# A change to a kernel

A Trainium2 kernel in raw Bass. Each change is traced through the code before it is run; then its result is given, and at the end why.

## The inputs

From the reference program:

~~~python
D_MODEL = 1024
BATCH = 1
SEQ = 256
DEPTH = 1
DEC_BATCH = 8
DEC_SEQ = 16
PAST_LEN = 512
CHUNK = 64
Q_BLOCK = 128
TOK_BLOCK = 128
EPS = 1e-6
H_A = 8
KVH_A = 2
GRP_A = H_A // KVH_A
DH_A = 64
H_IDX = 8
D_IDX = 64
TOPK_MAX = 256
H_B = 4
DK_B = 64
DV_B = 128
ROT_BASE = 10000.0
W_A = H_A * DH_A
W_B = H_B * DV_B
D_MIX = W_A + W_B
SPLIT_SIZES = (H_A * DH_A, KVH_A * DH_A, KVH_A * DH_A, H_IDX * D_IDX, D_IDX, H_IDX,
               H_B * DK_B, H_B * DK_B, H_B * DV_B, W_B)
D_IN = H_A * DH_A + 2 * KVH_A * DH_A + H_IDX * D_IDX + D_IDX + H_IDX + 2 * H_B * DK_B + H_B * DV_B + W_B
N_KEYS = 128
N_EXPERTS = N_KEYS * N_KEYS
PEER_HEADS = 8
PEER_TOPK = 16
D_PKEY = 256
D_PHALF = D_PKEY // 2
kernel_name = 'hybrid_dsa_retention_peer_stream_step'
_drawn_inputs = setup_inputs
def setup_inputs(seed: int = 0) -> dict:
    key = jax.random.key(seed)
    ks = jax.random.split(key, 16)
    def nrm(k, shape, s):
        return jax.random.normal(k, shape, jnp.float32) * s
    return {
        'x_prompt': nrm(ks[0], (BATCH, SEQ, D_MODEL), 1.0),
        'x_sample': nrm(ks[1], (DEC_BATCH, DEC_SEQ, D_MODEL), 1.0),
        'cache_attn_k': nrm(ks[2], (DEPTH, DEC_BATCH, PAST_LEN, KVH_A, DH_A), 1.0),
        'cache_attn_v': nrm(ks[3], (DEPTH, DEC_BATCH, PAST_LEN, KVH_A, DH_A), 1.0),
        'cache_idx_k': nrm(ks[4], (DEPTH, DEC_BATCH, PAST_LEN, D_IDX), 1.0),
        'state_retention': nrm(ks[5], (DEPTH, DEC_BATCH, H_B, DK_B, DV_B), 0.5),
        'ln1_g': 1.0 + nrm(ks[6], (DEPTH, D_MODEL), 0.02),
        'w_in': nrm(ks[7], (DEPTH, D_MODEL, D_IN), D_MODEL ** -0.5),
        'w_out': nrm(ks[8], (DEPTH, D_MIX, D_MODEL), D_MIX ** -0.5),
        'ln2_g': 1.0 + nrm(ks[9], (DEPTH, D_MODEL), 0.02),
        'peer_w_query': nrm(ks[10], (DEPTH, D_MODEL, PEER_HEADS * D_PKEY), D_MODEL ** -0.5),
        'peer_keys1': nrm(ks[11], (DEPTH, N_KEYS, D_PHALF), D_PHALF ** -0.5),
        'peer_keys2': nrm(ks[12], (DEPTH, N_KEYS, D_PHALF), D_PHALF ** -0.5),
        'peer_u': nrm(ks[13], (DEPTH, N_EXPERTS, D_MODEL), D_MODEL ** -0.5),
        'peer_v': nrm(ks[14], (DEPTH, N_EXPERTS, D_MODEL), PEER_HEADS ** -0.5),
        'ln_final_g': 1.0 + nrm(ks[15], (D_MODEL,), 0.02),
    }
def setup_inputs(seed=0):
    import zlib
    import numpy as np
    out = dict(_drawn_inputs(seed))
    spreads = {}
    factors = {}
    for name, (base, spread) in spreads.items():
        noise = np.random.default_rng([zlib.crc32(name.encode()), seed]).standard_normal(out[name].shape)
        drawn = base * np.exp(spread * noise) if base else spread * noise
        out[name] = jnp.asarray(drawn.astype(out[name].dtype))
    for name, factor in factors.items():
        out[name] = (out[name] * factor).astype(out[name].dtype)
    return out
~~~

## The kernel

This version passes the check below. Parts that the changes do not touch are left out, as marked.

~~~python
from contextlib import ExitStack
import numpy as np
import concourse.bass as bass
from concourse import mybir
F32 = mybir.dt.float32
BF16 = mybir.dt.bfloat16
U32 = mybir.dt.uint32
ALU = mybir.AluOpType
ACT = mybir.ActivationFunctionType
AX = mybir.AxisListType
P = 128
D = 1024
KC = D // P
TILES = 3
NTOK = TILES * P
STREAMS, STEPS, PAST = 8, 16, 512
HA, KVH, GRP, DH = 8, 2, 4, 64
HI = 8
HB, DK, DV = 4, 64, 128
# ... lines 20 to 23 left out
HP, KP, NK = 8, 16, 128
UNITS = TILES * HP
# ... lines 26 to 28 left out
RING = 2
# ... lines 30 to 33 left out
LG = [float(np.log(np.float32(1.0) - np.float32(2.0) ** np.float32(-5.0 - h))) for h in range(HB)]
def constants():
# ... lines 36 to 44 left out
    own = (t[:, None] // STEPS == np.arange(STREAMS)[None, :])
    kds = own[:, :, None] * np.exp((STEPS - 1 - t % STEPS)[:, None, None] * lg)
# ... lines 47 to 62 left out
    c["ident"] = np.eye(P)
    c["pair"] = (t[:, None] % 64 == t[None, :] % 64)
    return {k: np.ascontiguousarray(v, dtype=np.float32) for k, v in c.items()}
def build(nc, a, o):
    with ExitStack() as ctx:
# ... lines 68 to 72 left out
        ident = sb("ident", [P, P])
# ... lines 74 to 76 left out
        keysT = sb("keysT", [P, 2, NK])
        ids = sb("ids", [P, RING * KP], U32)
# ... lines 79 to 99 left out
        ps = ctx.enter_context(nc.psum_tensor("ps", [P, 8, 512], F32))
# ... lines 101 to 116 left out
        B = wtf[:, SLOT:3 * SLOT]
        C = wtf[:, 3 * SLOT:4 * SLOT]
# ... lines 119 to 159 left out
        vb = {0: vb0, 1: at(B, 7552, 512), 2: at(C, 0, 512)}
# ... lines 161 to 206 left out
        flat = [at(work, 3712 + i * 2 * KP, 2 * KP).rearrange("p (e k) -> p e k", e=2) for i in range(2)]
# ... lines 208 to 214 left out
        half_id = at(work, 3840, 32).rearrange("p (e k) -> p e k", e=2)
# ... lines 216 to 238 left out
        w_in = {n: sem("w_" + n) for n in ("kv", "qi", "qa", "vb", "qkb", "gb", "out0", "out1", "out2", "out3")}
# ... lines 240 to 268 left out
        q_twice, qz_zero, qz_set, qz_used, kz_set = (sem(n) for n in ("q_twice", "qz_zero", "qz_set", "qz_used", "kz_set"))
# ... lines 270 to 272 left out
        q_ps, q_sb, sc2_ps, topped, best_set, gexp, chosen, spread_ps, picked = (sem(n) for n in (
            "q_ps", "q_sb", "sc2_ps", "topped", "best_set", "gexp", "chosen", "spread_ps", "picked"))
# ... lines 275 to 277 left out
        chain = sem("dve_chain")
# ... lines 279 to 289 left out
        AHEAD, HURRIED, FAST = (1, 2, 15, 16), (2, 3, 7, 8, 11, 12, 16), (2, 3, 16, 17, 18)
# ... lines 291 to 303 left out
        def spread_psum(u):
            return ps[:, 5 if u else 4, 256:256 + 2 * KP]
        def own(u):
            return slice(u % RING * KP, (u % RING + 1) * KP)
        class Clock:
            now = -1
            def until(self, n):
                while self.now < n:
                    yield
# ... lines 313 to 318 left out
        def _(sp):
            sp.dma_start(x[:, 0, :], a["x"][0]).then_inc(x_in[0], 16)
            sp.dma_start(g1b, a["ln1_g"].partition_broadcast(P)).then_inc(g1_in, 16)
            sp.dma_start(ident[:], a["ident"]).then_inc(ident_in, 16)
# ... lines 323 to 330 left out
            for i, name in ((4, "qkb"), (3, "vb"), (5, "gb")):
# ... lines 332 to 336 left out
            def load_q(k):
                if k == 1:
                    sp.wait_ge(qa_ps, 3)
                elif 0 < k < 7:
                    sp.wait_ge(q_ps, [u for u in range(UNITS) if q_load(u) < k][-1] + 1)
# ... lines 342 to 410 left out
        def _(pool):
            def take_rstd(n):
                pool.wait_ge(msd, n + 1)
                pool.tensor_tensor(rstd[:, n:n + 1], ms[:, n:n + 1], half4[:, 0:1], ALU.pow).then_inc(rsd, 1)
            def group_rstd(t):
                pool.wait_ge(o_var, t + 1)
                pool.tensor_tensor(rstd4[:], veps[:], half4[:], ALU.pow).then_inc(o_rstd, 1)
            pool.memset(euler[:], float(np.e))
            pool.memset(half4[:], -0.5).then_inc(half_set, 1)
            pool.wait_ge(half_set, 1)
            for n in range(TILES):
                take_rstd(n)
            pool.wait_ge(kv_ps, TILES)
            pool.memset(wz, 0.0).then_inc(wz_zero, 1)
            group_rstd(0)
            pool.wait_ge(wout, 2)
            pool.memset(wz, 0.0).then_inc(wz_zero, 1)
            take_rstd(H2_STAT[0])
            def gate_exp(u):
                pool.wait_ge(best_set, u + 1)
                pool.tensor_tensor(ebest[:, u % 2, :], euler[:, 0:1].broadcast_to([P, KP]), below[:], ALU.pow).then_inc(gexp, 1)
            gate_exp(0)
            gates_after = {gate_after(u): u for u in range(1, UNITS)}
# ... lines 434 to 440 stand in the diff
                    pool.wait_ge(q_ps, 2)
                if SWITCH + G <= n < SWITCH + WIDE:
                    pool.wait_ge(wout, 2 * TILES)
                elif n >= G:
                    pool.wait_ge(acc, before // 2 + 1)
                pool.indirect_dma_start(row[s], None, a["uv"], bass.IndirectOffsetOnAxis(
                    ap=ids[:, own(n // KP).start + n % KP:own(n // KP).start + n % KP + 1], axis=0)).then_inc(landed[s], 16)
            def gather_last():
                first = UNITS * KP - 4
                pool.wait_ge(last_set, 1)
                half = [bass.IndirectOffsetOnAxis(ap=last_ids[:, j:j + 1], axis=0) for j in range(4)]
                quarter = bass.IndirectOffsetOnAxis(ap=last_ids[:, 4:5], axis=0)
                halves = a["uv"].rearrange("n (i d) -> (n i) d", i=2)
                quarters = a["uv"].rearrange("n (i d) -> (n i) d", i=4)
                for j in range(4):
                    s, _, before = ring(first + j)
                    pool.wait_ge(acc, before // 2 + 1)
                    pool.indirect_dma_start(row[s][:, 0:D], None, halves, half[j]).then_inc(landed[s], 16)
                for j in range(3):
                    s = ring(first + j)[0]
                    pool.indirect_dma_start(row[s][:, D:2 * D], None, halves, half[j], element_offset=D).then_inc(v_landed[j // 2], 16)
                for e in range(2):
                    s = ring(first + 3)[0]
                    pool.indirect_dma_start(row[s][:, D + e * 512:D + (e + 1) * 512], None, quarters, quarter,
                                            element_offset=D + e * 512).then_inc(v_landed[1 + e], 16)
            for n in range(UNITS * KP):
                if n < UNITS * KP - 4:
                    gather(n)
                elif n == UNITS * KP - 4:
# ... lines 470 to 479 left out
                if n == 103:
                    pool.wait_ge(same_set, 1)
                    pool.wait_ge(summed, OWN + 2)
                    pool.tensor_tensor(dmask_s, dmask_b[:, :, 0:P], same.rearrange("p (h i) -> p h i", h=1).broadcast_to([P, HB, P]),
                                       ALU.mult).then_inc(dmask_set, 1)
# ... lines 485 to 500 left out
        def _(pe):
            def mm(out, lhsT, rhs, start=True, stop=True):
                return nc.tensor.matmul(out, lhsT, rhs, start=start, stop=stop)
            def tr(out, in_, k=P):
                return nc.tensor.transpose(out, in_, ident[0:k, 0:k])
# ... lines 506 to 575 left out
            pe.wait_ge(w_in["qkb"], 16)
# ... lines 577 to 586 left out
            pe.wait_ge(w_in["vb"], 16)
# ... lines 588 to 672 left out
                pe.wait_ge(gained, e + 1)
                for c in range(4 * e, 4 * e + 4):
                    last = tr(ps[:, 3 * e, (c % 4) * P:(c % 4 + 1) * P], h2[:, c * P:(c + 1) * P])
                if e:
                    last.then_inc(h2t_ps, 1)
            def h2_t(t):
                pe.wait_ge(hready, TILES + t + 1)
                if t == 1:
                    pe.wait_ge(gb_sb, 3)
                    pe.wait_ge(mt_sb, 2)
                if t == 2:
                    pe.wait_ge(pv_sb, ATT[2] + STREAMS)
                for c in range(KC):
                    last = tr(ps[:, 3 * (c // 4), (c % 4) * P:(c % 4 + 1) * P], h2[:, c * P:(c + 1) * P])
                last.then_inc(h2t_ps, 1)
            def query_part(u, part):
                t, h = divmod(u, HP)
                if part == 0:
                    if h == 0:
                        pe.wait_ge(h2t_act, t + 1)
                        pe.wait_ge(h2t_dve, t + 1)
                    if u == 0:
                        pe.wait_ge(x1_done, 2)
# ... lines 696 to 702 stand in the diff
                    elif k == MOVED:
                        pe.wait_ge(q_moved, 4)
                    else:
                        pe.wait_ge(q_in[max(0, k - 6)], 16 * (k + 1 if k < 7 else 1))
                e, c0 = part // 4, part % 4 * 2
                for c in (c0, c0 + 1):
                    cols = slice(h % 2 * 256, h % 2 * 256 + 256)
                    head = held_q(h % 2, c) if q_load(u) == HELD else moved_q(c)[:, cols] if q_load(u) == MOVED else w_q(q_load(u))[:, c, cols]
                    last = mm(q_psum[:, e * P:(e + 1) * P], head[:, e * P:(e + 1) * P], h2T[:, c, :], c == 0, c == KC - 1)
                if part == 7:
                    last.then_inc(q_ps, 1)
            def query(u):
                for part in range(8):
                    query_part(u, part)
            def query_scores(u):
                if u == 0:
                    pe.wait_ge(keys_in, 32)
# ... lines 720 to 735 stand in the diff
                    for q in range(2):
                        last = mm(spread_psum(u)[64 * q:64 * q + 64, j * KP:(j + 1) * KP], ident[:, r],
                                  flat[u % 2].rearrange("p e (c q) -> p e q c", q=2)[:, :, q, :])
                last.then_inc(spread_ps, 1)
            def y_start(t):
                if t == 1:
                    pe.wait_ge(y_read, 1)
                if t == 2:
                    pe.wait_ge(h2r_set, 8)
                pe.wait_ge(x1_done, 2 * t + 2)
                for e in range(2):
                    last = mm(ps[:, Y_BANK[t] + e, :], ident[:], x[:, t, e * 512:(e + 1) * 512], t > 0, False)
                last.then_inc(y_init, 1)
            def add_experts(n, stop=False):
                pe.wait_ge(diagd, n + 2)
                for e in range(2):
                    if n == UNITS * KP - 4 and e == 0:
                        pe.wait_ge(v_landed[0], 32)
                    if n == UNITS * KP - 2:
                        if e == 1:
                            last.then_inc(y_half, 1)
                        pe.wait_ge(v_landed[1 + e], 16 if e else 32)
                    for j in range(2):
                        s = ring(n + j)[0]
                        last = mm(ps[64 * j:64 * j + 64, Y_BANK[n // (HP * KP)] + e, :], diag[s], row[s][:, D + e * 512:D + (e + 1) * 512], n == 0, stop)
                last.then_inc(acc, 1)
                if UNITS * KP - 12 <= n < UNITS * KP - 4:
                    for i in range(13 if n == UNITS * KP - 6 else 5):
                        mm(ps[:, 6, :], ident_bf[:], ident_bf[:].rearrange("p (g t) -> p g t", g=1).broadcast_to([P, 4, P]))
            mm(ps[:, 2, 0:P], e8[64:64 + HI, :], kiw[64:64 + HI, P:2 * P]).then_inc(w_ps, 1)
            h2_t0(0)
            index_queries(1, 6, 0, 3)
            h2_t0(1)
            index_queries(1, 6, 3, 7)
            query(0)
            index_queries(1, 6, 7, 9)
            query_scores(0)
            index_queries(1, 6, 9, 32)
            pe.wait_ge(gb_sb, 1)
            index_queries(2, 7, 0, 4)
            pe.wait_ge(qi_sb, 2)
            pe.wait_ge(wz_set, 2)
            dots_1(0)
# ... lines 779 to 785 stand in the diff
            sums_1(3)
            index_queries(2, 7, 4, 32)
            query(1)
            later_qa(0)
            query_scores(1)
            pe.wait_ge(qi_sb, 3)
            add_experts(0)
            later_qa(1)
            add_experts(2)
            pe.wait_ge(scored, 2)
            later_qa(2)
            later_qa(3)
            add_experts(4)
            clock = Clock()
            until = clock.until
            def next_queries():
                for u in range(2, UNITS):
                    yield from until(q_at(u))
                    for part in range(8):
                        query_part(u, part)
                        if part == 7 or part == 3 and u > 3 or part % 2 and u not in HURRIED:
                            yield
            def next_scores():
                for u in range(2, UNITS):
                    yield from until(scores_at(u))
                    query_scores(u)
            def next_spreads():
# ... lines 813 to 825 stand in the diff
                    if start == 32:
                        pe.wait_ge(pv_sb, 3)
                    if start == 36:
                        pe.wait_ge(vb_sb, 2)
                    if start == 42:
                        pe.wait_ge(vb_sb, 3)
                    if start == 48:
                        pe.wait_ge(gb_sb, 2)
                    natural(t, w, bank, 512, 0, 3)
                    yield
                    natural(t, w, bank, 512, 3, 6)
                    yield
                    natural(t, w, bank, 512, 6, 8).then_inc(s, 1)
            def prob_t1(c):
                pe.wait_ge(pscaled, ATT[1] + c + 1)
                if c == 1:
                    pe.wait_ge(expd, 3)
                for half, bank in enumerate((1, 2) if c == 0 else (0, 2)):
                    for j in range(4):
                        last = tr(ps[:, bank, j * P:(j + 1) * P], prob1[:, c, j, half * P:(half + 1) * P])
                    last.then_inc(pt_ps, 1)
            def values_1(c):
                pe.wait_ge(pt_sb, PT[1] + 2 * c + 2)
# ... lines 849 to 853 left out
            def retention_1():
# ... lines 855 to 870 left out
                for h in range(HB):
                    mm(ps[:, 0, h * P:(h + 1) * P], am1[:, h, P:2 * P], vb0[:, h * P:(h + 1) * P], True, False)
                    last = mm(ps[:, 0, h * P:(h + 1) * P], am1[:, h, 0:P], vb[1][:, h * P:(h + 1) * P], False, True)
# ... lines 874 to 876 left out
                for q in range(2):
                    for t in range(2):
                        kdn = kdn1 if t else kdn0
                        last = mm(ps[:, 1, q * 256:(q + 1) * 256], kdn[:, 2 * q:2 * q + 2, :],
                                  vb[t][:, q * 256:(q + 1) * 256], t == 0, t == 1)
# ... lines 882 to 905 left out
            def retention_2():
# ... lines 907 to 927 left out
                for h in range(HB):
                    mm(ps[:, 0, h * P:(h + 1) * P], am2[:, h, :], vb[2][:, h * P:(h + 1) * P], True, False)
# ... lines 930 to 935 left out
            def states_2():
                pe.wait_ge(kz_set, 4)
                pe.wait_ge(part_sb, 2)
                for q in range(4):
                    for h in range(HB):
                        last = mm(ps[:, q, h * P:(h + 1) * P], kz[q][:, h, :, :], vb[2][:, h * P:(h + 1) * P])
# ... lines 942 to 1026 left out
                    yield from until(70 if b == 4 else 56 + 3 * b)
                    if b > 0:
                        sums_2(b - 2)
                        sums_2(b - 1)
                    dots_2(b)
                    dots_2(b + 1)
                yield from until(80)
                sums_2(6)
                sums_2(7)
                yield from until(84)
                own_dots_2()
                yield from until(88)
                own_sums_2()
            def background():
                yield from attention_1()
                yield from retention_1()
                yield from until(56)
                yield from later_out(1, 3)
            def later_background():
                yield from until(78)
                h2_t(1)
                yield from until(94)
                pe.wait_ge(ret_in, 16)
                pe.wait_ge(relued, OWN + 2)
# ... lines 1051 to 1057 stand in the diff
                yield
                yield from retention_out_2(1)
                yield from until(138)
                yield from states_2()
                for b in range(STREAMS):
                    yield from until(ATT2 + 6 * b)
                    scores_2(b)
                    if b > 0:
                        prob_t2(b - 1)
                        yield from until(ATT2 + 6 * b + 4)
                        values_2(b - 1)
                yield from until(ATT2 + 6 * STREAMS)
                prob_t2(STREAMS - 1)
                yield from until(ATT2 + 6 * STREAMS + 4)
                values_2(STREAMS - 1)
                yield from until(ATT2 + 54)
                yield from later_out(2, 8)
                yield from until(ATT2 + 68)
                h2_t(2)
                yield from until(ATT2 + 74)
                pe.wait_ge(h2t_act, 3)
                pe.wait_ge(h2t_dve, 3)
                twice(2, 0, 0)
                twice(2, 1, 1)
# ... lines 1082 to 1092 left out
            for n in range(0, UNITS * KP, 2):
# ... lines 1094 to 1099 left out
        def _(act):
# ... lines 1101 to 1152 left out
            def square(n, src, scratch):
                A(scratch, src, ACT.Square, accum_out=sumsq[:, n:n + 1]).then_inc(sqd, 1)
# ... lines 1155 to 1161 left out
            def take_q(u):
# ... lines 1163 to 1165 left out
                copy(qT[:, u % 2, :, :], q_psum.rearrange("p (e t) -> p e t", e=2)).then_inc(q_sb, 1)
# ... lines 1167 to 1186 left out
            def exps_1(c):
                act.wait_ge(smax, ATT[1] + c + 1)
                banks = ((1, 2), (0, 3))[c]
                for j in range(4):
                    ins = A(prob1[:, c, j, :], ps[:, banks[j // 2], j % 2 * 256:(j % 2 + 1) * 256], ACT.Exp,
                            bias=negmax[:, 4 * c + j:4 * c + j + 1], scale=DH ** -0.5, accum_out=esum[:, 4 * c + j:4 * c + j + 1])
                ins.then_inc(expd, 1)
# ... lines 1194 to 1206 left out
            def weigh(n):
# ... lines 1208 to 1211 left out
                g = own(n // KP).start + n % KP
# ... lines 1213 to 1215 left out
            def next_queries():
                for u in range(2, UNITS):
                    yield from until(take_at(u))
                    take_q(u)
            def natural():
                for start, dst, t, bank, s, done, func in ((34, vb, 1, 3, vb_ps, vb_sb, ACT.Copy), (39, vb, 2, 2, vb_ps, vb_sb, ACT.Copy),
# ... lines 1222 to 1237 left out
                act.wait_ge(summed, CACHE + STREAMS)
                A(relu2[:, b, :], ps[:, 3 * b, :], ACT.Relu).then_inc(relued, 1)
            def relu_2(b):
                act.wait_ge(dots, CACHE + b + 1)
                if b >= 2:
                    act.wait_ge(summed, CACHE + b - 1)
                A(relu2[:, b % 2, :], ps[:, 3 * (b % 2), :], ACT.Relu).then_inc(relued, 1)
            def exp_2(b):
                act.wait_ge(smax, ATT[2] + b + 1)
                if b >= 2:
                    act.wait_ge(pt_ps, PT[2] + b - 1)
                A(prob2[:, b % 2, :], psf[:, 0:640], ACT.Exp, bias=negmax[:, 0:1], scale=DH ** -0.5,
                  accum_out=esum[:, 0:1]).then_inc(expd, 1)
            def prob_t2(b):
                act.wait_ge(pt_ps, PT[2] + b + 1)
                if b >= 1:
                    act.wait_ge(pv_ps, ATT[2] + b)
                copy(probT2, psf[:, 1024:1024 + 640]).then_inc(pt_sb, 1)
            def values_2(b):
                act.wait_ge(pv_ps, ATT[2] + b + 1)
                for k in range(KVH):
                    r = slice(64 * k, 64 * k + 64)
                    ins = copy(mixT[r, 0:GRP, b * STEPS:(b + 1) * STEPS],
# ... lines 1261 to 1269 stand in the diff
                yield from until(25)
                values_1(0)
                prob_t1(1)
                yield from until(28)
                values_1(1)
                yield from until(31)
                act.wait_ge(rt_ps, 2)
                copy(rT1, bank4(0)).then_inc(rt_sb, 1)
                yield from until(44)
                act.wait_ge(sp_ps, 1)
                for e in range(2):
                    ins = copy(snp[64 * e:64 * e + 64, :, :], ps[64 * e:64 * e + 64, 1, :].rearrange(
                        "p (q e v) -> p q e v", q=2, e=2)[:, :, e, :])
                    ins.then_inc(sp_sb, 1)
                yield from until(53)
                mix_take(1)
                for b in range(STREAMS):
                    if b == 6:
                        yield from until(73)
                        act.wait_ge(x1_done, 4)
                        square(H2_STAT[1], x[:, 1, :], h2)
                    yield from until(59 + 6 * (b // 2) + b % 2 + (2 if b in (4, 5) else 0))
                    relu_2(b)
# ... lines 1293 to 1297 left out
                yield
                own_relu_2(1)
                for i in range(1, 4):
                    yield from until(87 + 4 * i)
                    twice(1, i, 1)
                yield from until(97)
                act.wait_ge(qmask_ps, 1)
                copy(at(B, 3712, 512), ps[:, 3, :]).then_inc(qmask_set, 1)
                yield from until(100)
                act.wait_ge(rotated, 3)
                act.wait_ge(summed, CACHE + STREAMS)
                for b in range(2):
                    copy(rotq2[:, :, b, :, :], rot[2][:, 0:HB, :, :]).then_inc(q_twice, 1)
                yield from until(105)
                act.wait_ge(rt_ps, 3)
                copy(qTd, bank4(0)).then_inc(rt_sb, 1)
                act.wait_ge(rt_ps, 4)
                copy(kTs, ps[:, 1, 0:256].rearrange("p (s t) -> p s t", s=2)).then_inc(rt_sb, 1)
                yield from until(118)
                act.wait_ge(qz_used, HB)
                act.wait_ge(rotated, 3)
                for q in range(4):
                    for e in range(2):
                        for h in range(HB):
# ... lines 1322 to 1331 stand in the diff
                    act.wait_ge(ret_out, e + 1)
                    act.wait_ge(sp_out, 16)
                    copy(out_part2[e], ps[:, 1 + e, :]).then_inc(part_sb, 1)
                    for part in (2 * e, 2 * e + 1):
                        yield
                        if part == 0:
                            act.wait_ge(q_in[0], 16 * 5)
                        for c in (2 * part, 2 * part + 1):
                            ins = copy(moved_q(c), w_q(4)[:, c, :])
                        ins.then_inc(q_moved, 1)
                yield from until(147)
                act.wait_ge(qzb_zero, 1)
                for k in range(KVH):
                    r = slice(64 * k, 64 * k + 64)
                    copy(qzb[r, :, k, :, :], qaT[2][r, :, :].rearrange("p g (b t) -> p b g t", b=STREAMS)).then_inc(qzb_set, 1)
                    yield
                copy(selb, ident_bf[:].rearrange("p (b a t) -> p b a t", b=STREAMS, a=1).broadcast_to(
                    [P, STREAMS, 8, STEPS])).then_inc(sel_set, 1)
                for b in range(STREAMS):
                    yield from until(ATT2 + 5 + 6 * b)
                    exp_2(b)
                    if b > 0:
                        yield from until(ATT2 + 7 + 6 * b)
# ... lines 1355 to 1396 left out
            for n in range(UNITS * KP):
# ... lines 1398 to 1408 left out
            act.wait_ge(acc, UNITS * KP // 2)
# ... lines 1410 to 1420 left out
        def _(dve):
            V = nc.vector
            count = {}
            def then(ins, s=chain):
                key = s.name
                count[key] = count.get(key, 0) + 1
                ins.then_inc(s, 1)
                dve.wait_ge(s, count[key])
            def across(ins, s=chain):
                key = s.name
                count[key] = n = count.get(key, 0) + 1
# ... lines 1432 to 1436 left out
            def mean_square(n):
                dve.wait_ge(sqd, n + 1)
                then(V.tensor_scalar(ms[:, n:n + 1], sumsq[:, n:n + 1], 1.0 / D, EPS, ALU.mult, ALU.add), msd)
            def normed(out, n, t, gain, s):
                dve.wait_ge(rsd, n + 1)
                then(V.scalar_tensor_tensor(out, x[:, t, :], rstd[:, n:n + 1], gain, ALU.mult, ALU.mult), s)
            def set_weights(dst, c0=0, bank=2):
                then(V.tensor_tensor(
                    dst.rearrange("p (g s) -> p g s", s=144)[:, :, 0:STEPS],
                    ps[:, bank, c0:c0 + P].rearrange("p (g s) -> p g s", g=8),
                    m16[:].rearrange("p (a s) -> p a s", a=1).broadcast_to([P, 8, STEPS]), ALU.mult), wz_set)
# ... lines 1448 to 1457 left out
            def set_bias(bias, score):
                then(V.tensor_scalar(bias, score, -3.36e38, OFF, ALU.is_gt, ALU.mult), biased)
            def row_max(step, src, c, w):
                dve.wait_ge(sc_ps, step + 1)
                for i, part in enumerate(src):
                    m = w // len(src)
# ... lines 1464 to 1467 left out
                yield from across(V.tensor_scalar(negmax[:, c:c + w], rowmax[:, c:c + w], -(DH ** -0.5), None, ALU.mult), smax)
            def scale_probs(step, prob, c, w):
# ... lines 1470 to 1472 left out
                yield from across(V.tensor_tensor(prob, prob, resum[:, c:c + w].rearrange("p (j a) -> p j a", a=1).broadcast_to(shape),
                                                  ALU.mult), pscaled)
            def rotate(t, bank, cs, scratch):
                dve.wait_ge(qk_ps, t + 1)
                src = ps[:, bank, :].rearrange("p (q h e d) -> p q h e d", q=2, h=HB, e=2)
                dst = rot[t].rearrange("p (q h) e d -> p q h e d", q=2)
                prod = scratch.rearrange("p (e i h d) -> p e i h d", e=2, i=2, h=HB)
                for q in range(2):
                    for e in range(2):
                        for i in range(2):
                            tab = cs[:, i, q:q + 1, :].broadcast_to([P, HB, DK // 2])
                            ins = V.tensor_tensor(prod[:, e, i, :, :], src[:, q, :, e, :], tab, ALU.mult)
                    then(ins)
                    V.tensor_tensor(dst[:, q, :, 0, :], prod[:, 0, 0, :, :], prod[:, 1, 1, :, :], ALU.subtract)
                    ins = V.tensor_tensor(dst[:, q, :, 1, :], prod[:, 0, 1, :, :], prod[:, 1, 0, :, :], ALU.add)
                    then(ins, rotated if q else chain)
                    if q == 0:
                        yield
            def decayed(out, t):
                then(V.tensor_tensor(out, rot[t][:, HB:2 * HB, :, :].rearrange("p h e d -> p h (e d)"),
                                     kd[:, t * HB:(t + 1) * HB].rearrange("p (h a) -> p h a", a=1).broadcast_to([P, HB, DK]),
                                     ALU.mult), kdec)
            def o_stats(t, bank):
# ... lines 1496 to 1501 left out
                then(V.tensor_scalar(veps[:], mv[:, :, 1], EPS, None, ALU.add), o_var)
            def o_normed(t, bank):
                dve.wait_ge(o_rstd, t + 1)
                for h in range(HB):
                    ins = V.tensor_scalar(mixnat[t][:, h * P:(h + 1) * P], ps[:, bank, h * P:(h + 1) * P],
                                          mv[:, h, 0:1], rstd4[:, h:h + 1], ALU.subtract, ALU.mult)
                then(ins)
                dve.wait_ge(gb_sb, t + 1)
                then(V.tensor_tensor(mixnat[t], mixnat[t], gs[t], ALU.mult), o_norm)
            def add_mix(t, e):
                dve.wait_ge(wout, 2 * t + e + 1)
                if t > 0:
                    dve.wait_ge(x_in[t], 32)
                half = x[:, t, e * 512:(e + 1) * 512]
                then(V.tensor_tensor(half, ps[:, (4 + e, 1, 1 + e)[t], :], half, ALU.add), x1_done if t < 2 else chain)
                if t == 2:
                    dve.wait_ge(part_sb, 2)
                    then(V.tensor_tensor(half, half, out_part2[e], ALU.add), x1_done)
            def h2_take(t):
                dve.wait_ge(h2t_ps, t + 1)
                if t == 0:
                    dve.wait_ge(sqd, H2_STAT[0] + 1)
                if t > 0:
                    dve.wait_ge(q_ps, t * HP)
                then(V.tensor_copy(h2T[:, 4:8, :], bank4(3)), h2t_dve)
            def top16_halves(u):
                dve.wait_ge(sc2_ps, u + 1)
# ... lines 1529 to 1535 stand in the diff
                    ins = V.match_replace(out=rest[e], in_to_replace=top[:, e, 0:8], in_values=s[e], imm_value=TAKEN)
                yield from across(ins)
                for e in range(2):
                    ins = V.max(out=top[:, e, 8:16], in_=rest[e])
                yield from across(ins)
                for e in range(2):
                    ins = V.max_index(topi[:, e, 0:8], top[:, e, 0:8], s[e])
                yield from across(ins, topped)
                for e in range(2):
                    if u >= 1 and e == 1:
                        dve.wait_ge(gexp, u)
                    ins = V.max_index(topi[:, e, 8:16], top[:, e, 8:16], rest[e])
                yield from across(ins)
            def top16_pairs(u):
                then(V.tensor_copy(topf, topi))
                c4 = cand.rearrange("p (i j) -> p i j", i=KP)
                yield from across(V.tensor_tensor(c4, top[:, 0, :].rearrange("p (i a) -> p i a", a=1).broadcast_to([P, KP, KP]),
                                                  top[:, 1:2, :].broadcast_to([P, KP, KP]), ALU.add))
                then(V.max(out=best[:, 0:8], in_=cand))
                yield from across(V.match_replace(out=cand2, in_to_replace=best[:, 0:8], in_values=cand, imm_value=TAKEN))
                then(V.max(out=best[:, 8:16], in_=cand2))
                if u < HP:
                    ins = V.tensor_scalar(below[:], best, best[:, 0:1], rstd[:, H2_STAT[0]:H2_STAT[0] + 1],
                                          ALU.subtract, ALU.mult)
                else:
                    ins = V.tensor_scalar(below[:], best, best[:, 0:1], None, ALU.subtract)
                yield from across(ins, best_set)
                V.max_index(besti[:, 0:8], best[:, 0:8], cand)
                yield from across(V.max_index(besti[:, 8:16], best[:, 8:16], cand2))
            def top16_ids(u):
                V.tensor_scalar(rank[:, 0, :], besti, 4, None, ALU.logical_shift_right)
                then(V.tensor_scalar(rank[:, 1, :], besti, 15, None, ALU.bitwise_and))
                yield from across(V.tensor_copy(rankf, rank))
                yield from across(V.tensor_tensor(hot, rankf.rearrange("p e (k a) -> p e k a", a=1).broadcast_to([P, 2, KP, KP]),
                                                  iota[:].rearrange("p (e a r) -> p e a r", e=1, a=1).broadcast_to([P, 2, KP, KP]),
                                                  ALU.is_equal))
# ... lines 1572 to 1593 stand in the diff
            def top16(u):
                yield from top16_halves(u)
                yield from top16_pairs(u)
                yield from top16_ids(u)
            def whole(steps):
                for _ in steps:
                    pass
            def first_norm(t):
                mean_square(t)
                if t == 0:
                    dve.wait_ge(g1_in, 16)
                normed(hnat[:, t % 2, :], t, t, g1b, hready)
            def first_take(t):
                dve.wait_ge(ht_ps, t + 1)
                dst = hT12[:, 4:8, (t - 1) * P:t * P] if t else hT0[:, 4:8, :]
                then(V.tensor_copy(dst, bank4(2 * (t % 2) + 1)), ht_dve)
            then(V.memset(ident_bf[:], 0.0), blank)
            first_norm(0)
            first_take(0)
            first_norm(1)
            first_norm(2)
            first_take(1)
            first_take(2)
            dve.wait_ge(warmed, 1)
            dve.wait_ge(ident_in, 16)
            then(V.tensor_copy(ident_bf[:], ident[:]))
# ... lines 1620 to 1630 left out
            then(V.tensor_tensor(score0, ps[:, 3, 0:P], bar[:, 0:P], ALU.add), scored)
# ... lines 1632 to 1639 left out
            for e in range(2):
                ins = V.tensor_tensor(am0[:, e::2, :], ps[:, 3 + e, 0:2 * P].rearrange("p (h i) -> p h i", h=2),
                                      dmask_a[:, e::2, 0:P], ALU.mult)
# ... lines 1643 to 1648 left out
            for e in range(2):
                add_mix(0, e)
                half = slice(e * 512, (e + 1) * 512)
                then(V.tensor_tensor(h2[:, half], x[:, 0, half], g2b[:, half], ALU.mult), gained)
# ... lines 1653 to 1655 left out
            then(V.tensor_scalar(h2, h2, rstd[:, H2_STAT[0]:H2_STAT[0] + 1], None, ALU.mult), hready)
# ... lines 1657 to 1663 left out
            then(V.tensor_tensor(score1[:, P:2 * P], ps[:, 3, P:2 * P], bar[:, 0:P], ALU.add), scored)
# ... lines 1665 to 1669 left out
            def next_top16():
# ... lines 1671 to 1674 left out
                for u in range(2, UNITS):
# ... lines 1676 to 1679 left out
            def next_spreads():
                for u in range(1, UNITS):
# ... lines 1682 to 1695 left out
            def retention_1():
# ... lines 1697 to 1702 left out
                for e in range(2):
                    ins = V.tensor_tensor(am1[:, e::2, :], ps[:, e, :].rearrange("p (h i) -> p h i", h=2),
                                          dmask_b[:, e::2, :], ALU.mult)
# ... lines 1706 to 1730 left out
            def retention_2():
                yield from until(107)
                dve.wait_ge(qz_zero, 1)
                dve.wait_ge(qmask_set, 1)
                dve.wait_ge(dmask_set, 1)
                dve.wait_ge(rt_sb, 3)
                def set_qz(h):
                    if h >= 2:
                        dve.wait_ge(qz_used, h - 1)
                    then(V.tensor_tensor(qz[:, h % 2, :].rearrange("p (q n) -> p q n", q=4)[:, :, 0:2 * STEPS],
                                         qTd[:, h, :].rearrange("p (q n) -> p q n", q=4),
                                         qmask[:, h, :].rearrange("p (q n) -> p q n", q=4), ALU.mult), qz_set)
                set_qz(0)
                set_qz(1)
                yield from until(110)
                dve.wait_ge(s_ps, 3)
                for e in range(2):
                    ins = V.tensor_tensor(am2[:, e::2, :], ps[:, 2 + e, 0:2 * P].rearrange("p (h i) -> p h i", h=2),
                                          dmask_s[:, e::2, :], ALU.mult)
                then(ins, s_masked)
                yield from until(114)
                set_qz(2)
                set_qz(3)
# ... lines 1754 to 1760 stand in the diff
                for h in range(HB):
                    V.scalar_tensor_tensor(s0[:, :, h, :], s0[:, :, h, :], float(np.exp(STEPS * LG[h])),
                                           ps[:, 0:4, h * P:(h + 1) * P], ALU.mult, ALU.add).then_inc(ss_sb, 1)
                    if h == 1:
                        yield
            def index_2():
                yield from until(83)
                dve.wait_ge(summed, CACHE + STREAMS)
                then(V.tensor_copy(score2[:, 0:512], ps[:, 2, :]), scored)
                yield from until(92)
                dve.wait_ge(summed, OWN + 2)
                then(V.tensor_tensor(score2[:, 512:640], ps[:, 2, 0:P], bar[:, P:2 * P], ALU.add), scored)
                yield
                for r in range(0, TOPK[2], 8):
                    if r == 72:
                        yield from until(129)
                    if r == 120:
                        yield from until(145)
                    for part in range(2):
                        yield from score_round(score2, r, TOPK[2], part)
                set_bias(bias2, score2)
            def attend_2():
                for b in range(STREAMS):
# ... lines 1784 to 1816 left out
            for n in range(UNITS * KP):
# ... lines 1818 to 1821 left out
                elif n % (HP * KP) == 0:
                    dve.wait_ge(h2r_set, 4 * t)
                dve.wait_ge(landed[s], count_landed * 16)
                V.tensor_tensor_reduce(row[s][:, 0:D], row[s][:, 0:D], h2r[t][:, n % 2, :], 1.0, 0.0, ALU.mult, ALU.add,
# ... lines 1826 to 1829 left out
            then(V.tensor_scalar(half_sum[:], sumsq[:, 0:1], EPS, None, ALU.add), half_ms)
            then(V.tensor_tensor(x[:, 2, 0:512], ps[:, 0, :], gfb[:, 0:512], ALU.mult), gained)
            dve.wait_ge(sqd, Y_STAT[2] + 1)
            then(V.tensor_scalar(ms[:, last], sumsq[:, last], half_sum[:], None, ALU.add))
            dve.wait_ge(rooted, 1)
            then(V.reciprocal(rgsum[:], root[:]))
            then(V.scalar_tensor_tensor(gsum[:], ms[:, last], rgsum[:], rgsum[:], ALU.mult, ALU.mult))
            then(V.tensor_scalar(gsum[:], gsum[:], -0.5, 1.5, ALU.mult, ALU.add))
            then(V.tensor_tensor(rstd[:, last], rgsum[:], gsum[:], ALU.mult), rsd_dve)
            then(V.scalar_tensor_tensor(x[:, 2, 512:D], ps[:, 1, :], rstd[:, last], gfb[:, 512:D], ALU.mult, ALU.mult), y_out)
# ... lines 1840 to 1874 left out
    ins = {k: nc.dram_tensor(f"in_{k}", v.shape, mybir.dt.from_np(v.dtype), kind="ExternalInput").ap()
           for k, v in arrays.items()}
# ... lines 1877 to 1890 left out
~~~

## The check

Each version is built for the chip and then run in the instruction-level simulator with its race detector on. The run must end, and the outputs must be finite and agree with the reference within bounds. A version can fail by a data race, a semaphore race, a deadlock, NaN or inf, wrong values, a read of memory that it has not written, or a refusal by the build. The simulator fills memory that was never written with NaN and refuses most reads of bytes that still belong to an earlier tile.

## Change 1, to the kernel above

~~~diff
--- before.py
+++ after.py
@@ -434,7 +434,7 @@
             def gather(n):
                 s, _, before = ring(n)
                 if n % KP == 0:
-                    pool.wait_ge(picked, n // KP + 1)
+                    pool.wait_ge(picked, n // KP + 2 if n else 1)
                 if n == 4:
                     pool.wait_ge(qi_ps, 3)
                 if n == 6:
@@ -696,7 +696,7 @@
                     if u >= 1:
                         pe.wait_ge(q_sb, u)
                     if u == 1:
-                        pe.wait_ge(picked, 1)
+                        pe.wait_ge(picked, 2)
                     k = q_load(u)
                     if k == HELD:
                         pe.wait_ge(q_held, 5)
@@ -720,16 +720,23 @@
                 if u >= 1:
                     pe.wait_ge(topped, u)
                 if u >= 2:
-                    pe.wait_ge(picked, u if u - 1 in AHEAD else u - 1)
+                    pe.wait_ge(picked, u + 1 if u - 1 in AHEAD else u)
                 pe.wait_ge(q_sb, u + 1)
                 for e in range(2):
                     last = mm(sc_psum[:, e * P:(e + 1) * P], qT[:, u % 2, e, :], keysT[:, e, :])
                 last.then_inc(sc2_ps, 1)
+            def spread_first():
+                pe.wait_ge(q_sb, 1)
+                for k in range(2):
+                    pe.wait_ge(chosen, k + 1)
+                    for j in range(2):
+                        for q in range(2):
+                            last = mm(spread_psum(0)[64 * q:64 * q + 64, j * KP + k * 8:j * KP + k * 8 + 8], ident[:, 64 * j:64 * j + 64],
+                                      flat[0].rearrange("p e (c q) -> p e q c", q=2)[:, k, q, :])
+                    last.then_inc(spread_ps, 1)
             def spread_out(u):
-                pe.wait_ge(chosen, u + 1)
-                if u == 0:
-                    pe.wait_ge(q_sb, 1)
-                elif u not in AHEAD:
+                pe.wait_ge(chosen, u + 2)
+                if u not in AHEAD:
                     pe.wait_ge(topped, min(u + 2, UNITS))
                 for j in range(2):
                     r = slice(64 * j, 64 * j + 64)
@@ -779,7 +786,7 @@
             dots_1(1)
             dots_1(2)
             sums_1(0)
-            spread_out(0)
+            spread_first()
             dots_1(3)
             sums_1(1)
             sums_1(2)
@@ -813,13 +820,13 @@
                 for u in range(1, UNITS):
                     yield from until(spread_at(u))
                     spread_out(u)
-            PROJECTIONS = ((18, "qkb", 1, 3), (26, "vb", 1, 3), (32, "vb", 2, 2),
+            PROJECTIONS = ((16, "qkb", 1, 3), (26, "vb", 1, 3), (32, "vb", 2, 2),
                            (36, "gb", 1, 3), (42, "qkb", 2, 2), (48, "gb", 2, 3))
             def projections():
                 for start, name, t, bank in PROJECTIONS:
                     yield from until(start)
                     w, s = {"qkb": (w_qkb, qk_ps), "vb": (w_vb, vb_ps), "gb": (w_gb, gb_ps)}[name]
-                    if start == 18:
+                    if start == 16:
                         pe.wait_ge(expd, 3)
                     if start == 26:
                         pe.wait_ge(rotated, 2)
@@ -1051,7 +1058,7 @@
                 mm(ps[:, 3, :], qtab[:, 0:P], qtab[:, P:P + 512]).then_inc(qmask_ps, 1)
                 yield from until(102)
                 yield from retention_2()
-                yield from until(124)
+                yield from until(126)
                 mix_t(2)
                 yield from until(128)
                 yield from retention_out_2(0)
@@ -1261,9 +1268,9 @@
                                ps[r, 3, P + k * 64:P + (k + 1) * 64].rearrange("p (g t) -> p g t", g=GRP))
                 ins.then_inc(pv_sb, 1)
             def background():
+                yield from until(13)
+                exps_1(0)
                 yield from until(15)
-                exps_1(0)
-                yield
                 exps_1(1)
                 yield from until(22)
                 prob_t1(0)
@@ -1322,10 +1329,10 @@
                             col = (2 + 2 * q + e) * HB + h
                             ins = A(kz[q][:, h, e, :], rot[2][:, HB + h, :, :].rearrange("p e d -> p (e d)"), ACT.Copy,
                                     scale=kd[:, col:col + 1])
-                        if e == 0 or q == 3:
-                            yield
-                    ins.then_inc(kz_set, 1)
-                yield from until(126)
+                        if e == 1:
+                            ins.then_inc(kz_set, 1)
+                        yield
+                yield from until(128)
                 mix_take(2)
                 for e in range(2):
                     yield from until(132 + 4 * e)
@@ -1529,7 +1536,7 @@
                 s = [sc_psum[:, e * P:(e + 1) * P] for e in range(2)]
                 for e in range(2):
                     if u >= 1 and e == 1:
-                        dve.wait_ge(chosen, u)
+                        dve.wait_ge(chosen, u + 1)
                     ins = V.max(out=top[:, e, 0:8], in_=s[e])
                 yield from across(ins)
                 for e in range(2):
@@ -1572,22 +1579,25 @@
                 yield from across(V.tensor_tensor(hot, hot, topf.rearrange("p e (a r) -> p e a r", a=1).broadcast_to([P, 2, KP, KP]),
                                                   ALU.mult))
                 yield from across(V.tensor_reduce(half_id, hot, AX.X, ALU.add))
-                V.scalar_tensor_tensor(flat[u % 2][:, 0, :], half_id[:, 0, :], float(NK), half_id[:, 1, :], ALU.mult, ALU.add).then_inc(chain, 1)
-                count[chain.name] += 1
+                V.scalar_tensor_tensor(flat[u % 2][:, 0, :], half_id[:, 0, :], float(NK), half_id[:, 1, :], ALU.mult, ALU.add).then_inc(chain if u else chosen, 1)
+                if u:
+                    count[chain.name] += 1
                 dve.wait_ge(gexp, u + 1)
                 then(V.tensor_reduce(gsum[:], ebest[:, u % 2, :], AX.X, ALU.add))
                 then(V.reciprocal(rgsum[:], gsum[:]))
                 V.tensor_scalar(flat[u % 2][:, 1, :], ebest[:, u % 2, :], rgsum[:], None, ALU.mult).then_inc(chosen, 1)
                 yield
             def spread_take(u):
-                dve.wait_ge(spread_ps, u + 1)
+                dve.wait_ge(spread_ps, u + 2 if u else 1)
                 src = spread_psum(u).rearrange("p (j e c) -> p e c j", j=2, e=2)
-                V.tensor_copy(ids[:, own(u)].rearrange("p (c j) -> p c j", j=2), src[:, 0, :, :])
-                if u >= 1:
-                    dve.wait_ge(picked, u)
+                ins = V.tensor_copy(ids[:, own(u)].rearrange("p (c j) -> p c j", j=2), src[:, 0, :, :])
+                if u == 0:
+                    ins.then_inc(picked, 1)
+                    dve.wait_ge(spread_ps, 2)
+                dve.wait_ge(picked, u + 1)
                 V.tensor_copy(gates[:, own(u)].rearrange("p (c j) -> p c j", j=2), src[:, 1, :, :]).then_inc(picked, 1)
                 if u == UNITS - 1:
-                    dve.wait_ge(picked, UNITS)
+                    dve.wait_ge(picked, UNITS + 1)
                     four = ids[:, own(u).start + KP - 4:own(u).start + KP]
                     V.tensor_scalar(last_ids[:, 0:4], four, 1, None, ALU.logical_shift_left)
                     then(V.tensor_scalar(last_ids[:, 4:5], four[:, 3:4], 2, None, ALU.logical_shift_left), last_set)
@@ -1754,7 +1764,7 @@
                 yield from until(118)
                 dve.wait_ge(qz_used, HB)
                 o_stats(2, 0)
-                yield from until(121)
+                yield from until(123)
                 o_normed(2, 0)
                 yield from until(143)
                 dve.wait_ge(ss_ps, 1)
~~~

### Trace

1. The hunks, in order.
 - Pool `gather`: the first gather of unit u>0 waits `picked` u+2, and n=0 waits 1.
 - PE `query_part`: u=1 waits `picked` 2.
 - PE `query_scores`: both `picked` counts rise by one.
 - PE `spread_first` is new: bank 4, columns 256..287, reads `flat[0]`, waits `chosen` 1 and 2, increments `spread_ps` twice. `spread_out` now waits `chosen` u+2.
 - The call `spread_out(0)` becomes `spread_first()`.
 - `PROJECTIONS` "qkb" for tile 1 moves from 18 to 16 (bank 3). `mix_t(2)` moves from 124 to 126.
 - ACT: `exps_1(0)` moves to 13; `kz_set` is incremented inside the e loop with 8 yields; `mix_take(2)` moves to 128.
 - DVE: `top16_halves` waits `chosen` u+1; `top16_ids` gives `chosen` an extra increment at u=0; `spread_take` gives `picked` an extra one and reads bank 4 in two parts; `o_normed` moves to 123.

2. Semaphore arithmetic for `chosen`. At u=0 the id write of `flat[0][:, 0, :]` makes it 1 and the gate write makes it 2. At u=1 only the gate write increments: 3. At u=23 it ends at 25. `spread_out(1)` waits 3, `spread_out(23)` waits 25. `top16_halves(1)` waits 2, which is unit 0 complete. All increments are DVE's, and that queue is strict FIFO. The `chain` count is raised only `if u`, which matches the `then_inc(chain if u else chosen, 1)`; the next `then` at u=0 waits for a value that is reached.

3. `picked`. At u=0: ids gives 1, gates gives 2. u=1 gives 3, u=23 gives 25. `gather(16)` waits 1+2=3, `gather(0)` waits 1, which covers its ids. `gather(368)` waits 25. `query_scores(2)` waits 3 if 1 is in AHEAD (it is), meaning unit 1 is taken; formerly 2, equal in meaning. `query_scores(4)`: 3 is not in AHEAD, so it waits 4, meaning unit 2. The last block waits `UNITS + 1` = 25. Counts agree.

4. `spread_ps`. `spread_first` gives 1 and 2; `spread_out(1)` gives 3, and `spread_take(1)` waits 3. The last waits 25 of 25. No count is off.

5. Shapes of `spread_first`. The old matmul put `[:, :, q, :]` (e=2, c=8) at columns j*16..j*16+15, so e selects 8 columns. The new one puts `[:, k, q, :]`, 8 columns, at j*16+k*8. `ident[:, 64 * j:64 * j + 64]` is the former `r`. For j=1, k=1 the columns are 24..31 of the 32. Output partitions 64q..64q+63 are as before. Each has start=True; that clears written bits of bank × quadrant, not data, and these matmuls do not accumulate, so the k=0 values survive k=1. The values are right.

6. Could PE and DVE meet in bank 4? The PE side for k=1: `pe.wait_ge(chosen, 2)`, then four matmuls into `ps[:, 4, 256 + ...]`, all four quadrants. The DVE side: `dve.wait_ge(spread_ps, 1)`, then `V.tensor_copy(ids..., src[:, 0, :, :])`, reading bank 4 on all 128 partitions, columns 256..263 and 272..279. The k=1 matmuls write columns 264..271 and 280..287. The bytes are disjoint, but the bank and quadrants are the same.

7. Is there an order between those two? From DVE to PE: `chosen` 2 comes from the gate write in `top16_ids(0)`, which precedes the ids copy on DVE, so it does not say the copy is done. Nothing PE waits on before k=1 is the new `picked` increment. From PE to DVE: the copy waits only `spread_ps` 1, given by the k=0 matmuls. The wait for `spread_ps` 2 stands after the copy. So once the gate write completes, PE starts k=1 and DVE reaches the copy with its wait already met.

8. Could the copy be issued before the gate write, so that DVE's own order separates them? In the passing version `spread_take(0)` waits for a `spread_ps` that needed the gate write's `chosen`, so it stands after `top16_ids(0)`; the diff does not move the call. The call line itself is left out, and so is any wait between the two. The split into two copies only has use if no such wait covers the k=1 matmuls. The old code had one wait on all of the spread before any read, so the hazard is new.

9. The Trainium skill, PSUM page, says that two engines on one bank × quadrant at once raise a collision even at disjoint columns, and that a guard must be by bank, not address. The kernel's other waits fit that: `spread_first` waits `q_sb` 1 first, and `query_part(1)` waits for `picked`.

10. ACT timing. `exps_1(0)` at 13 waits on `smax` itself. "qkb" at 16 waits `expd` 3, which ACT gives at 15; PE has then issued n up to 14, so no cycle shows. `kz_set`: `if e == 1` sits at e level, so q=0..3 gives 4, as `states_2` waits. From 118 the 8 yields reach 126, before 128.

11. `o_normed` at 123 precedes `mix_t(2)` at 126 and `mix_take(2)` at 128. PE's output step at 128 may wait for ACT at 128, whose work needs only earlier experts. The ring lines are left out; nothing printed closes a cycle. ACT's wait inside `weigh` is left out too; no fault is claimed there.

12. Weighing: counts, shapes and values hold. The one fault found is the unordered pair in bank 4, the DVE ids read against PE's k=1 writes. It comes at unit 0, ahead of any gather, and the printed waits leave it open. The forecast is a bank conflict reported as a data race, with some doubt from the left-out call site.

Verdict before the run: it fails with a data race (chance of passing: 17 in 100).

### Result

The version failed with a data race.

~~~text
PsumBankConflict: PSUM bank conflict (core 0): DVE READ(ps) and the earlier PE WRITE(ps) both use PSUM bank 4, partitions 0-31, and nothing orders them: the earlier instruction is PE instruction #311 and engine DVE is only synchronized with PE instructions through #308.
Prior Instruction I-2190 :  PE Matmult out=[dt.float32@ps_set+2328:[[4096, 64], [1, 8]]] in=[dt.float32@work_set+3728:[[4128, 128], [2, 8]], dt.float32@ident_set+64:[[128, 128], [1, 64]]] start_tensor_calc=True stop_tensor_calc=True tile_size=(128, 64) tile_position=(0, 0) 
Current Instruction I-7370 : DVE TensorCopy wait:S[spread_ps]>=1 out=[dt.uint32@ids_set:[[32, 128], [1, 16]]] in=[dt.float32@ps_set+2304:[[4096, 128], [1, 8], [16, 2]]]  update:S[picked]++1
~~~

## Trying a fix

Step 7 found it: PE #311 is the k=1 write at 2328 = 4·512 + 280, bank 4; `spread_ps` 1 covers only #308. PE needs `picked` 1 before k=1; delaying DVE until `spread_ps` 2 would undo the early ids.

~~~diff
--- before.py
+++ after.py
@@ -730,4 +730,6 @@
                 for k in range(2):
                     pe.wait_ge(chosen, k + 1)
+                    if k:
+                        pe.wait_ge(picked, 1)
                     for j in range(2):
                         for q in range(2):
~~~

The ids read now ends before PE's k=1 writes, and the gates read already waits `spread_ps` 2. The new risk is a cycle, but the ids copy needs only `spread_ps` 1, and the message shows DVE synchronized through #308 there, so likely no later PE work precedes it. `picked` 2 follows the new wait. What remains is a second fault in left-out waits, such as `weigh`, or in the moved clock steps. Chance of passing: 82 in 100.

The patched version passed the check.

The run confirms that the new wait removes the reported pair and closes no cycle in the simulator, where the try had said "likely"; the patched version was not run on a chip. It cures the fault and keeps the early ids. It gives up the overlap of the k=1 matmuls with the ids copy, and PE work behind `spread_first` waits too. The moved clock steps passed along with the rest, none tested alone.

## Why change 1 failed

The deciding rule, in the message and on the Trainium skill's PSUM page, goes by bank and 32-partition quadrant, not by bytes. Before the change, `spread_take` waited for a `spread_ps` count that stood for the whole spread, so none of its reads of bank 4 could meet a write of that spread.

On a chip the result could be wrong if the accesses overlap: the page gives `PSUM_COLLISION` and wrong data for colliding reads, here expert ids.

The trace in hindsight. The trace's forecast was right. Steps 6 and 7 decided it, and step 9 supplied the rule. Step 8 is false in "The split into two copies only has use": the earlier `spread_take` already copied ids and gates separately. Only the separate waits and the `picked` increment after the ids copy are new, so that inference from purpose was a guess. Step 8 also rested on the left-out call site; the result settles that no hidden wait covered the k=1 write. Step 10's "PE has then issued n up to 14" and step 11's ring doubts rested on left-out lines. The patched version's pass shows no reported deadlock there.

To carry over. Accesses by two engines that share a PSUM bank and any 32-partition quadrant of it need an order between them, even at disjoint columns. When one PSUM handoff is split so that the reader starts on the first half, check whether the producer's second half shares a bank and any quadrant with the first read, and whether a wait orders the two.
